# A change to a kernel

A Trainium2 kernel in raw Bass. Each change is traced through the code before it is run; then its result is given, and at the end why.

## The inputs

From the reference program:

~~~python
D_MODEL = 1024
BATCH = 1
SEQ = 1024
DEPTH = 1
CHUNK = 64
HG_HEADS = 4
HG_DK = 128
HG_DV = 128
HG_QK_W = HG_HEADS * HG_DK
HG_V_W = HG_HEADS * HG_DV
ATT_HEADS = 8
ATT_KV_HEADS = 2
ATT_GROUP = ATT_HEADS // ATT_KV_HEADS
ATT_DH = 64
ATT_Q_W = ATT_HEADS * ATT_DH
ATT_KV_W = ATT_KV_HEADS * ATT_DH
WINDOW = 128
WINDOW_CHUNKS = WINDOW // CHUNK
MIX_W = HG_V_W + ATT_Q_W
IN_WIDTHS = (HG_QK_W, HG_QK_W, HG_V_W, HG_V_W, ATT_Q_W, ATT_KV_W, ATT_KV_W)
IN_DIM = sum(IN_WIDTHS)
IN_SPLITS = tuple(sum(IN_WIDTHS[:i + 1]) for i in range(len(IN_WIDTHS) - 1))
N_BUCKETS = 32
MAX_DISTANCE = 128
N_GROUPS = 4
EXPERTS_PER_GROUP = 8
N_EXPERTS = N_GROUPS * EXPERTS_PER_GROUP
TOP_K = 2
D_EXPERT = 512
EXPERT_BLOCK = 256
ALPHA = (2.0 * DEPTH) ** 0.25
BETA = (8.0 * DEPTH) ** -0.25
EPS = 1e-5
kernel_name = "hybrid_hgrn2_swa_sink_hmoe_block"
_drawn_inputs = setup_inputs
def setup_inputs(seed: int = 0) -> dict:
    key = jax.random.key(seed)
    ks = jax.random.split(key, 24)
    L, D = DEPTH, D_MODEL
    def nrm(k, shape, scale):
        return jax.random.normal(k, shape, jnp.float32) * scale
    col_scale = jnp.concatenate([
        jnp.ones((2 * HG_QK_W,), jnp.float32), jnp.full((HG_V_W,), BETA, jnp.float32),
        jnp.ones((HG_V_W + ATT_Q_W + ATT_KV_W,), jnp.float32), jnp.full((ATT_KV_W,), BETA, jnp.float32)])
    return {
        "x": nrm(ks[0], (BATCH, SEQ, D), 1.0),
        "c": nrm(ks[1], (BATCH, D), 1.0),
        "w_in": nrm(ks[2], (L, D, IN_DIM), D ** -0.5) * col_scale,
        "b_in": nrm(ks[3], (L, IN_DIM), 0.02),
        "w_out": nrm(ks[4], (L, MIX_W, D), MIX_W ** -0.5) * BETA,
        "hg_lower": nrm(ks[5], (L + 1, HG_QK_W), 1.0),
        "hg_norm": 1.0 + nrm(ks[6], (L, HG_DV), 0.02),
        "attn_sinks": nrm(ks[7], (L, ATT_HEADS), 0.5),
        "rel_bias": nrm(ks[8], (N_BUCKETS, ATT_HEADS), 0.5),
        "ada_w": nrm(ks[9], (L, D, 6 * D), 0.5 * D ** -0.5),
        "ada_b": nrm(ks[10], (L, 6 * D), 0.02),
        "ln1_g": 1.0 + nrm(ks[11], (L, D), 0.02),
        "ln1_b": nrm(ks[12], (L, D), 0.02),
        "ln2_g": 1.0 + nrm(ks[13], (L, D), 0.02),
        "ln2_b": nrm(ks[14], (L, D), 0.02),
        "w_group": nrm(ks[15], (L, D, N_GROUPS), D ** -0.5),
        "b_group": nrm(ks[16], (L, N_GROUPS), 0.01),
        "w_sub": nrm(ks[17], (L, D, N_EXPERTS), D ** -0.5),
        "b_sub": nrm(ks[18], (L, N_EXPERTS), 0.01),
        "w1": nrm(ks[19], (L, N_EXPERTS, D, D_EXPERT), D ** -0.5),
        "w3": nrm(ks[20], (L, N_EXPERTS, D, D_EXPERT), D ** -0.5) * BETA,
        "w2": nrm(ks[21], (L, N_EXPERTS, D_EXPERT, D), D_EXPERT ** -0.5) * BETA,
    }
def setup_inputs(seed=0):
    import zlib
    import numpy as np
    out = dict(_drawn_inputs(seed))
    spreads = {}
    factors = {'b_in': 8.0,
     'hg_lower': 8.0,
     'hg_norm': 38.069,
     'attn_sinks': 64.0,
     'rel_bias': 8.0,
     'ada_b': 7.154,
     'ln1_g': 7.925,
     'ln1_b': 8.016,
     'ln2_g': 7.618,
     'ln2_b': 7.876,
     'b_group': 64.0,
     'b_sub': 64.0,
     'w_group': 5.041,
     'w_sub': 5.306,
     'w1': 4.964,
     'w3': 4.593,
     'w2': 4.613}
    for name, (base, spread) in spreads.items():
        noise = np.random.default_rng([zlib.crc32(name.encode()), seed]).standard_normal(out[name].shape)
        drawn = base * np.exp(spread * noise) if base else spread * noise
        out[name] = __import__('jax').numpy.asarray(drawn.astype(out[name].dtype))
    for name, factor in factors.items():
        out[name] = (out[name] * factor).astype(out[name].dtype)
    return out
~~~

## The kernel

This version passes the check below. Parts that the changes do not touch are left out, as marked.

~~~python
from contextlib import ExitStack
import numpy as np
import concourse.bass as bass
from concourse import mybir
P = 128
D = 1024
T = 1024
KD = D // P
NT = T // P
CHUNK = 64
HEADS = 4
HALF = 512
UNITS = HEADS * 2
LEVELS = [32, 16, 8, 4, 2, 1]
AH = 8
KVH = 2
GRP = 4
DH = 64
BAND = 192
DIFFS = 320
NE = 32
NG = 4
EPG = 8
DE = 512
MAX_BLOCKS = 48
COLS = MAX_BLOCKS + 2
ALPHA = 2.0 ** 0.25
EPS = 1e-5
NEG = -1.0e30
SLOT = 4096
OUTS = [((1, 1024, 1024), "float32")]
def block_kernel(nc, x, c, w_in, b_in_row, b_in_cols, w_out, hg_lower_cols, hg_norm, attn_sinks, rel_bias,
# ... lines 33 to 35 left out
    ALU, ACT, AX = mybir.AluOpType, mybir.ActivationFunctionType, mybir.AxisListType
    ctx = ExitStack()
    with ctx:
        def sb(name, shape, dt=f32):
            return ctx.enter_context(nc.sbuf_tensor(name, shape, dt))
        def sem(name):
            return ctx.enter_context(nc.semaphore(name))
        ring = sb("ring", [P, 6 * SLOT])
# ... lines 44 to 55 left out
        def slot(s):
            return ring[:, s * SLOT:(s + 1) * SLOT]
# ... lines 58 to 62 left out
        cut = [0]
        def part(n):
            cut[0] += n
            assert cut[0] <= 17792, cut[0]
            return area[:, cut[0] - n:cut[0]]
# ... lines 68 to 80 left out
        cut[0] = hg0
# ... lines 82 to 91 left out
        cut[0] = 0
# ... lines 93 to 102 left out
        before = part(9 * NE).rearrange("p (t e) -> p t e", t=9)
# ... lines 104 to 107 left out
        cut[0] = 0
# ... lines 109 to 113 left out
        yo = [part(D) for _ in range(2)]
        gt2, g2, b2 = part(D), part(D), part(D)
        ya = [ring[:, i * D:(i + 1) * D] for i in range(2)]
        yb = [ring[:, (2 + i) * D:(3 + i) * D] for i in range(2)]
        fo = [ring[:, (4 + i) * D:(5 + i) * D] for i in range(2)]
        at = [0]
        def bit(*shape):
            n = int(np.prod(shape))
            at[0] += n
            assert at[0] <= 1024
            v = small[:, at[0] - n:at[0]]
            if len(shape) == 2:
                v = v.rearrange("p (a b) -> p a b", a=shape[0])
            return v
# ... lines 128 to 158 left out
        blki = sb("blki", [P, 2, NT], i32)
        rowi = sb("rowi", [P, 2, NT], i32)
        addri = sb("addri", [P, 2, NT], i32)
        ebi = sb("ebi", [P, 48], i32)
        npi = sb("npi", [P, 2], i32)
        slot_tok = sb("slot_tok", [P, COLS], i32)
        pick = [sb(f"pick{i}", [P, 1], i32) for i in range(2)]
        ps = ctx.enter_context(nc.psum_tensor("ps", [P, 8 * 512], f32))
        def bank(b, n=1):
            return ps[:, b * 512:(b + n) * 512]
        diffs_d = nc.dram_tensor("diffs_d", [P, AH, DIFFS], f32).ap()
        gates_d = nc.dram_tensor("gates_d", [2, D], f32).ap()
        n2_d = nc.dram_tensor("n2_d", [T, D], f32).ap()
        table_d = nc.dram_tensor("table_d", [P * COLS, 1], i32).ap()
        y_d = nc.dram_tensor("y_d", [(MAX_BLOCKS + 2) * P, D], f32).ap()
        piece_in = [sem(f"piece_in{s}") for s in range(4)]
        consts_in, cols_in, rows_in, x_in = sem("consts_in"), sem("cols_in"), sem("rows_in"), [sem("x_in0"), sem("x_in1")]
        set_up, filled = sem("set_up"), sem("filled")
        cond_e, cond_ready = sem("cond_e"), sem("cond_ready")
        xn_ready, xt_done, xt_evac = sem("xn_ready"), sem("xt_done"), sem("xt_evac")
        ada_summed, mod_done, mod_read, row_out = sem("ada_summed"), sem("mod_done"), sem("mod_read"), sem("row_out")
        lowexp = sem("lowexp")
        rel_rows, trep_done, trep_read, diffs_out, bias_in, bias_ready = (
            sem("rel_rows"), sem("trep_done"), sem("trep_read"), sem("diffs_out"), sem("bias_in"), sem("bias_ready"))
        v_done, v_evac = sem("v_done"), sem("v_evac")
        z_done, z_act, z_dve, z_sig, q_dec = (sem(n) for n in ("z_done", "z_act", "z_dve", "z_sig", "q_dec"))
        var_ready, rstd_ready, rms_ready = sem("var_ready"), sem("rstd_ready"), sem("rms_ready")
        blocks_out, spare_out = sem("blocks_out"), sem("spare_out")
        row_ready, sa_clear = sem("row_ready"), sem("sa_clear")
# ... lines 188 to 199 left out
        w1_in, w3_in, w2_in = ([sem(f"{n}_in{b}") for b in range(2)] for n in ("w1", "w3", "w2"))
        pick_ready = sem("pick_ready")
        xg_in = [sem(f"xg_in{b}") for b in range(2)]
        xg_t, xT_evac, g_done, u2_done, silu_out, hid_ready, ht_done, ht_evac, y_done, y_act, y_dve = (sem(n) for n in (
            "xg_t", "xT_evac", "g_done", "u2_done", "silu_out", "hid_ready", "ht_done", "ht_evac", "y_done",
            "y_act", "y_dve"))
        y_out = [sem(f"y_out{b}") for b in range(2)]
        ya_in, yb_in = [sem("ya_in0"), sem("ya_in1")], [sem("yb_in0"), sem("yb_in1")]
        ys_read, fin_ready, fin_out = sem("ys_read"), sem("fin_ready"), [sem("fin_out0"), sem("fin_out1")]
        fin_rows = sem("fin_rows")
        v_chain, a_chain, p_chain = sem("v_chain"), sem("a_chain"), sem("p_chain")
        held = {0: ["ada0", "hi", "hf", "wo1"], 1: ["ada1", "kv", "hq"],
# ... lines 212 to 214 left out
        W_COL = {"hq": 0, "hf": 512, "hi": 1024, "hg": 1536, "aq": 2048, "kv": 2560}
        Z0 = 10
        Z_ALL = Z0 + 3 * UNITS
        def arrived(eng, name):
            s, n = place[name]
            eng.wait_ge(piece_in[s], 16 * n)
        def view(name, n=512):
            return slot(place[name][0])[:, 0:KD * n].rearrange("p (k f) -> p k f", k=KD)
# ... lines 223 to 226 left out
        def _(sp):
            def load(name, src, dst):
                s, n = place[name]
                sp.dma_start(dst, src).then_inc(piece_in[s], 16)
            def load_ada(n):
                load(f"ada{n}", ada_v[:, :, n * 512:(n + 1) * 512], view(f"ada{n}"))
            def load_z(name, n=512):
                load(name, w_in_v[:, :, W_COL[name]:W_COL[name] + n], view(name, n))
            for n in range(4):
                load_ada(n)
            sp.wait_ge(ada_summed, 1)
            load_z("hi")
            sp.wait_ge(ada_summed, 2)
            load_z("kv", 256)
            for n in range(4, 12):
                sp.wait_ge(ada_summed, n - 1)
                load_ada(n)
            sp.wait_ge(v_done, NT)
            load_z("hf")
            sp.wait_ge(ada_summed, 11)
            load_z("aq")
            sp.wait_ge(z_done, 2)
            load_z("hq")
            sp.wait_ge(ada_summed, 12)
            load_z("hg")
            sp.wait_ge(z_done, Z0)
            load("wo0", w_out[0, 0:512, :].rearrange("(m p) n -> p m n", p=P), slot(2).rearrange("p (m n) -> p m n", m=4))
            sp.wait_ge(z_done, Z_ALL - 2)
            wo1 = slot(0).rearrange("p (m n) -> p m n", m=4)
            for g in range(KVH):
                rows = w_out[0, 512 + g * 256:768 + g * 256, :].rearrange("(j p) n -> p j n", p=DH)
                sp.dma_start(wo1[g * DH:(g + 1) * DH, :, :], rows).then_inc(piece_in[0], 16)
            sp.wait_ge(plan_ready, 1)
            pairs = sp.value_load(npi[0:1, 0:1], min_val=1, max_val=MAX_BLOCKS // 2)
            with sp.Fori(0, pairs) as i:
                for b in range(2):
                    j = i * 2 + b
                    e = sp.value_load(ebi[0:1, bass.ds(j, 1)], min_val=0, max_val=NE - 1)
                    sp.wait_ge(g_done, j + 1)
                    sp.dma_start(slot(3 * b), w1[0][bass.ds(e, 1)].rearrange("o (p k) f -> (o p) (k f)", p=P)).then_inc(w1_in[b], 16)
                    sp.wait_ge(u2_done, j + 1)
                    sp.dma_start(slot(3 * b + 1), w3[0][bass.ds(e, 1)].rearrange("o (p k) f -> (o p) (k f)", p=P)).then_inc(w3_in[b], 16)
                    sp.wait_ge(y_done, j * 2)
                    sp.dma_start(slot(3 * b + 2), w2[0][bass.ds(e, 1)].rearrange("o (p k) f -> (o p) (k f)", p=P)).then_inc(w2_in[b], 16)
        @block.gpsimd
        def _(pool):
            nc.gpsimd.memset(ones[:], 1.0).then_inc(set_up, 1)
            nc.gpsimd.memset(keep[:], 1.0).then_inc(filled, 1)
            nc.gpsimd.memset(slot_tok[:], 0).then_inc(set_up, 1)
            nc.gpsimd.memset(eps, EPS)
            nc.gpsimd.memset(mean[:], 1.0 / P).then_inc(set_up, 1)
            pool.wait_ge(filled, 1)
            nc.gpsimd.memset(keep[:].rearrange("p (c s) -> p c s", s=CHUNK)[:, :, 0:1], 0.0).then_inc(set_up, 1)
            pool.wait_ge(set_up, 4)
            pool.dma_start(table_d.rearrange("(p j) o -> p (j o)", p=P), slot_tok[:]).then_inc(table_out, 16)
            pool.wait_ge(trep_read, AH)
            pool.dma_start(diffs_d, trep).then_inc(diffs_out, 16)
            pool.wait_ge(diffs_out, 16)
            skewed = bass.AP(tensor=diffs_d.tensor, offset=P - 1, ap=[[AH * DIFFS - 1, P], [DIFFS, AH], [1, BAND]])
            pool.dma_start(bias, skewed).then_inc(bias_in, 16)
            for r in range(4):
# ... lines 288 to 291 left out
            for ch in range(2):
                for t in range(NT):
                    nc.gpsimd.indirect_dma_start(
                        out=table_d, out_offset=bass.IndirectOffsetOnAxis(ap=addri[:, ch, t:t + 1], axis=0),
                        in_=tokens[:, t:t + 1], in_offset=None).then_inc(scattered, 16)
            pool.wait_ge(scattered, 16 * 2 * NT)
            pool.dma_start(slot_tok[:], table_d.rearrange("(p j) o -> p (j o)", p=P)).then_inc(table_in, 16)
            pool.wait_ge(table_in, 16)
            for b in range(2):
                pool.wait_ge(n2_out[b], 16 * NT // 2)
            def gather(b):
                nc.gpsimd.indirect_dma_start(
                    out=xg[b], out_offset=None, in_=n2_d,
                    in_offset=bass.IndirectOffsetOnAxis(ap=pick[b][:, 0:1], axis=0)).then_inc(xg_in[b], 16)
            pool.wait_ge(plan_ready, 1)
            pairs = pool.value_load(npi[0:1, 0:1], min_val=1, max_val=MAX_BLOCKS // 2)
            picks = pool.alloc_register("picks")
            pool.reg_mov(picks, 2)
            nc.gpsimd.tensor_copy(pick[0][:], slot_tok[:, 0:1]).then_inc(pick_ready, 1)
            pool.wait_ge(pick_ready, 1)
            gather(0)
            pool.wait_ge(fin_rows, 16 * 3)
            with pool.Fori(pairs, MAX_BLOCKS // 2 + 1) as i:
                for b in range(2):
                    pool.dma_start(y_d[bass.ds((i * 2 + b) * P, P), :], gt2).then_inc(spare_out, 16)
            with pool.Fori(0, pairs) as i:
                for b in range(2):
                    nb = 1 - b
                    j = i * 2 + b
                    pool.wait_ge(xg_t, j)
                    if nb == 0:
                        pool.wait_ge(xg_in[0], i * 16 + 16)
                    else:
                        pool.wait_ge(xg_in[1], i * 16)
                    nc.gpsimd.tensor_copy(pick[nb][:], slot_tok[:, bass.ds(j + 1, 1)]).then_inc(pick_ready, 1)
                    pool.wait_ge(pick_ready, picks)
                    pool.reg_add(picks, picks, 1)
                    gather(nb)
            pool.wait_ge(blocks_out, 1)
            for t in range(NT):
                if t >= 2:
                    pool.wait_ge(ys_read, t - 1)
                for ch, (buf, got) in enumerate(((ya, ya_in), (yb, yb_in))):
                    nc.gpsimd.indirect_dma_start(
                        out=buf[t % 2], out_offset=None, in_=y_d,
                        in_offset=bass.IndirectOffsetOnAxis(ap=sloti[:, ch, t:t + 1], axis=0)).then_inc(got[t % 2], 16)
        @block.scalar
        def _(act):
            n_link = [0]
            def link(ins):
                n_link[0] += 1
                ins.then_inc(a_chain, 1)
                act.wait_ge(a_chain, n_link[0])
            n_norm = [0]
            def root(s):
                n_norm[0] += 1
                act.wait_ge(var_ready, n_norm[0])
                link(nc.scalar.activation(rstd[:, s, :], mv[:, s, 1:2], ACT.Ln, bias=eps))
                nc.scalar.activation(rstd[:, s, :], rstd[:, s, :], ACT.Exp, scale=-0.5).then_inc(rstd_ready, 1)
            def evac_x(t):
                act.wait_ge(xt_done, t + 1)
                for k in range(KD):
                    last = nc.scalar.activation(hT[:, k, t * P:(t + 1) * P],
                                                bank(4 + 2 * (t % 2), 2)[:, k * P:(k + 1) * P], ACT.Identity,
                                                bias=modc[:, 0, k:k + 1], scale=modc[:, 1, k:k + 1])
                last.then_inc(xt_evac, 1)
            def sigmoid(z, col, dst, sem_out):
                act.wait_ge(z_done, z + 1)
                nc.scalar.activation(dst, bank(z % 2), ACT.Exp, bias=nbcols[:, col:col + 1], scale=-1.0).then_inc(z_act, 1)
                act.wait_ge(z_act, z + 1)
                link(nc.scalar.activation(dst, dst, ACT.Ln, bias=ones[:, 0:1]))
                nc.scalar.activation(dst, dst, ACT.Exp, scale=-1.0).then_inc(sem_out, 1)
# ... lines 364 to 400 left out
            for z in range(Z0):
                act.wait_ge(z_done, z + 1)
                half = z % 2
                dst = kT[:, half * HALF:(half + 1) * HALF] if z < 2 else mixT[:, 4 + (z - 2) // 2, half * HALF:(half + 1) * HALF]
                col = 20 if z < 2 else 16 + (z - 2) // 2
                nc.scalar.activation(dst, bank(z % 2), ACT.Identity, bias=bcols[:, col:col + 1]).then_inc(z_act, 1)
            def attn_exp(n):
                act.wait_ge(s_shift, n + 1)
                lo = CHUNK if n < 2 else 0
                v = sa_all[n % 2][:, 64:].rearrange("p (h k) -> p h k", h=GRP)[:, :, lo:]
                nc.scalar.activation(v, v, ACT.Exp)
                nc.scalar.activation(esink[:, n % 2, :], esink[:, n % 2, :], ACT.Exp).then_inc(p_exp, 1)
            def attn_evac(n):
                i, g = n // 2, n % 2
                act.wait_ge(pt_done, n + 1)
                last = nc.scalar.activation(pto, bank(4), ACT.Copy)
                if i:
                    last = nc.scalar.activation(ptp[CHUNK:P, :], bank(5)[CHUNK:P, 0:GRP * CHUNK], ACT.Copy)
                last.then_inc(pt_evac, 1)
            def attn_out(n):
                i, g = n // 2, n % 2
                act.wait_ge(o_done, n + 1)
                nc.scalar.activation(mixT[g * DH:(g + 1) * DH, 4:8, i * P:(i + 1) * P],
                                     bank(4)[g * DH:(g + 1) * DH, :].rearrange("p (j t) -> p j t", j=GRP),
                                     ACT.Copy).then_inc(o_evac, 1)
            def exp_level(u, lv):
                act.wait_ge(e_in, 6 * u + lv + 1)
                nc.scalar.activation(ebuf[lv % 2], ebuf[lv % 2], ACT.Exp).then_inc(e_out, 1)
            act.wait_ge(row_out, 16 * 4)
            for period in range(UNITS + 1):
                u = period - 1
                for part3 in range(3):
# ... lines 433 to 437 left out
                    if u >= 0:
# ... lines 439 to 450 left out
                        elif part3 == 1:
# ... lines 452 to 454 left out
                            nc.scalar.activation(kdT, bank(7), ACT.Copy).then_inc(kdt_evac, 1)
                        else:
                            act.wait_ge(ho_done, u + 1)
                            nc.scalar.activation(sq, bank(6), ACT.Square).then_inc(sq_ready, 1)
# ... lines 459 to 496 left out
            act.wait_ge(rexp_in, 1)
            nc.scalar.activation(gexp, gexp, ACT.Exp).then_inc(rexp_out, 1)
            act.wait_ge(rexp_in, 2)
            nc.scalar.activation(ex, ex, ACT.Exp).then_inc(rexp_out, 1)
            act.wait_ge(plan_ready, 1)
            for dst, src in ((gt2, gates_d[1:2, :]), (g2, ln2_g), (b2, ln2_b)):
                act.dma_start(dst, src.broadcast_to([P, D])).then_inc(fin_rows, 16)
            pairs = act.value_load(npi[0:1, 0:1], min_val=1, max_val=MAX_BLOCKS // 2)
            def evac_block(b, count):
                act.wait_ge(xg_t, count)
                for k in range(KD):
                    last = nc.scalar.activation(xT[b][:, k * P:(k + 1) * P], bank(0, 2)[:, k * P:(k + 1) * P],
                                                ACT.Identity, bias=modc[:, 3, k:k + 1], scale=modc[:, 4, k:k + 1])
                last.then_inc(xT_evac, 1)
            evac_block(0, 1)
            with act.Fori(0, pairs) as i:
                for b in range(2):
                    j = i * 2 + b
                    act.wait_ge(g_done, j + 3)
                    act.wait_ge(hid_ready, j)
                    nc.scalar.activation(sl[b], bank(2), ACT.Silu).then_inc(silu_out, 1)
                    evac_block(1 - b, j + 2)
                    act.wait_ge(y_done, j * 2 + 3)
                    act.wait_ge(y_out[b], i * 16)
                    nc.scalar.activation(yo[b][:, 0:HALF], bank(6), ACT.Copy).then_inc(y_act, 1)
                    act.wait_ge(y_act, j + 1)
                    act.wait_ge(y_dve, j + 1)
                    act.dma_start(y_d[bass.ds(j * P, P), :], yo[b]).then_inc(y_out[b], 16)
            for t in range(NT):
                root(0)
                act.wait_ge(fin_ready, t + 1)
                act.dma_start(out[0, t * P:(t + 1) * P, :], fo[t % 2]).then_inc(fin_out[t % 2], 16)
            for b in range(2):
                act.wait_ge(fin_out[b], 16 * NT // 2)
        @block.vector
        def _(dve):
            n_link = [0]
            def link(ins):
                n_link[0] += 1
                ins.then_inc(v_chain, 1)
                dve.wait_ge(v_chain, n_link[0])
            V = nc.vector
            n_norm = [0]
            def normalise(src, dst, s, done=None):
                V.bn_stats(stats[:, s, 0:6], src[:, 0:512])
                link(V.bn_stats(stats[:, s, 6:12], src[:, 512:1024]))
                V.bn_aggr(mv[:, s, :], stats[:, s, :]).then_inc(var_ready, 1)
                n_norm[0] += 1
                dve.wait_ge(var_ready, n_norm[0])
                dve.wait_ge(rstd_ready, n_norm[0])
                ins = V.tensor_scalar(dst, src, mv[:, s, 0:1], rstd[:, s, :], ALU.subtract, ALU.mult)
                if done is None:
                    link(ins)
                else:
                    ins.then_inc(done, 1)
            def layer_norm1(t):
                dve.wait_ge(x_in[t % 2], 16 * (t // 2 + 1))
                if t >= 2:
                    dve.wait_ge(xt_done, t - 1)
                normalise(xin[t % 2], xn[t % 2], t % 2, xn_ready)
            def ada_sum(n):
                arrived(dve, f"ada{n}")
                if n >= 2:
                    dve.wait_ge(mod_done, n - 1)
                a, w = acc[n % 2], view(f"ada{n}")
                link(V.tensor_scalar(a, w[:, 0, :], cond[:, 0:1], None, ALU.mult))
                for k in range(1, KD):
                    ins = V.scalar_tensor_tensor(a, w[:, k, :], cond[:, k:k + 1], a, ALU.mult, ALU.add)
                    if k < KD - 1:
                        link(ins)
                ins.then_inc(ada_summed, 1)
            def take_row(r):
                dve.wait_ge(mod_done, (5, 6, 11, 12)[r])
                if r:
                    dve.wait_ge(row_out, 16 * r)
                V.tensor_copy(rowbuf, bank(3)).then_inc(row_ready, 1)
# ... lines 573 to 619 left out
            def attn_shift(n):
                i, g = n // 2, n % 2
                lo = CHUNK if i == 0 else 0
                v = sa_all[n % 2][:, 64:].rearrange("p (h k) -> p h k", h=GRP)[:, :, lo:]
                src = bank(2, 2).rearrange("p (h k) -> p h k", h=GRP)[:, :, lo:BAND]
# ... lines 625 to 633 left out
            def attn_divide(n):
                i = n // 2
                lo = CHUNK if i == 0 else 0
                v = sa_all[n % 2][:, 64:].rearrange("p (h k) -> p h k", h=GRP)[:, :, lo:]
                dve.wait_ge(p_exp, n + 1)
                link(V.tensor_reduce(sums[:, n % 2, :], v, AX.X, ALU.add))
                link(V.tensor_tensor(sums[:, n % 2, :], sums[:, n % 2, :], esink[:, n % 2, :], ALU.add))
                link(V.reciprocal(rden[:, n % 2, :], sums[:, n % 2, :]))
                V.tensor_tensor(v, v, rden[:, n % 2, :, None].broadcast_to([P, GRP, BAND - lo]), ALU.mult).then_inc(p_ready, 1)
            def halves(buf, w):
                v = buf.rearrange("p (n two w) -> p n two w", two=2, w=w)
                return v[:, :, 0, :], v[:, :, 1, :]
            def level_exponent(u, lv):
                w = LEVELS[lv]
                lo, hi = halves(bcum, w)
                elo, ehi = halves(ebuf[lv % 2], w)
                ref = lo[:, :, w - 1:w].broadcast_to([P, HALF // (2 * w), w])
                if lv == 1:
                    dve.wait_ge(scanned, u + 1)
                V.tensor_tensor(elo, ref, lo, ALU.subtract)
                V.tensor_tensor(ehi, hi, ref, ALU.subtract).then_inc(e_in, 1)
            def level_factors(u, lv):
                w = LEVELS[lv]
                klo, _ = halves(kbuf, w)
                _, qhi = halves(qbuf[u % 2], w)
                elo, ehi = halves(ebuf[lv % 2], w)
                xlo, xhi = halves(xbuf[lv % 2], w)
                dve.wait_ge(e_out, 6 * u + lv + 1)
                if lv >= 2:
                    dve.wait_ge(gram_done, 7 * u + lv)
                V.tensor_tensor(xlo, klo, elo, ALU.mult)
                V.tensor_tensor(xhi, qhi, ehi, ALU.mult).then_inc(x_ready, 1)
            def take_gram(u, s):
                dve.wait_ge(gram_done, 7 * u + s + 1)
                g = bank(6 + s % 2).rearrange("p (i t) -> p i t", i=4)
                sc = score.rearrange("p (i t) -> p i t", i=4)
                if s == 0:
                    V.tensor_tensor(sc, g, ident[:, None, :].broadcast_to([P, 4, P]), ALU.mult).then_inc(gram_read, 1)
                else:
                    dve.wait_ge(gram_read, 7 * u + s)
                    V.copy_predicated(sc, masks[:, None, s * P:(s + 1) * P].broadcast_to([P, 4, P]), g).then_inc(gram_read, 1)
            for period in range(UNITS + 1):
                u = period - 1
                h, half = u // 2, u % 2
                for part3 in range(3):
# ... lines 679 to 720 left out
                    if u >= 0 and part3 == 2:
                        dve.wait_ge(u_done, u + 1)
                        upd = bank(6, 2).rearrange("p (o c v) -> p c o v", o=2, c=4)
                        if half == 0:
                            link(V.memset(state[:, 0, :], 0.0))
                        else:
                            link(V.tensor_copy(state[:, 0, :], carry))
                        for cc in range(7):
# ... lines 729 to 735 left out
                    if period < UNITS and part3:
                        z = Z0 + n
                        ph, phalf = period // 2, period % 2
                        dst = qbuf[period % 2] if part3 == 1 else mixT[:, ph, phalf * HALF:(phalf + 1) * HALF]
                        col = (0 if part3 == 1 else 12) + ph
                        dve.wait_ge(z_sig, n + 1)
                        V.scalar_tensor_tensor(dst, bank(z % 2), bcols[:, col:col + 1], dst, ALU.add, ALU.mult).then_inc(z_dve, 1)
# ... lines 743 to 818 left out
            link(V.tensor_tensor(blkcmp[0:1], iota48[0:1, :, None].broadcast_to([1, 48, NE]),
                                 bend[0:1, None, :].broadcast_to([1, 48, NE]), ALU.is_ge))
            link(V.tensor_reduce(ebf[0:1], blkcmp[0:1], AX.X, ALU.add))
            link(V.tensor_scalar(ebf[0:1], ebf[0:1], float(NE - 1), None, ALU.min))
            link(V.tensor_copy(ebi[0:1], ebf[0:1]))
            link(V.tensor_scalar(cnt[0:1, 0:1], bend[0:1, NE - 1:NE], 1.0, None, ALU.add))
            link(V.tensor_copy(npi[0:1, 1:2], cnt[0:1, 0:1]))
            link(V.tensor_scalar(npi[0:1, 0:1], npi[0:1, 1:2], 1, None, ALU.arith_shift_right))
            link(V.tensor_copy(cnt[0:1, 1:2], npi[0:1, 0:1]))
            link(V.tensor_scalar(cnt[0:1, 1:2], cnt[0:1, 1:2], -1.0, float(MAX_BLOCKS // 2 + 1), ALU.mult, ALU.add))
            V.tensor_copy(npi[0:1, 1:2], cnt[0:1, 1:2]).then_inc(plan_ready, 1)
            dve.wait_ge(plan_ready, 1)
            pairs = dve.value_load(npi[0:1, 0:1], min_val=1, max_val=MAX_BLOCKS // 2)
            spare = dve.value_load(npi[0:1, 1:2], min_val=1, max_val=MAX_BLOCKS // 2)
            with dve.Fori(0, pairs) as i:
                for b in range(2):
                    j = i * 2 + b
                    dve.wait_ge(u2_done, j + 3)
                    dve.wait_ge(silu_out, j + 1)
                    V.tensor_tensor(hid[b], sl[b], bank(3), ALU.mult).then_inc(hid_ready, 1)
                    dve.wait_ge(ht_done, j + 1)
                    V.tensor_copy(hidT[b], bank(4)).then_inc(ht_evac, 1)
                    dve.wait_ge(y_done, j * 2 + 4)
                    dve.wait_ge(y_out[b], i * 16)
                    V.tensor_copy(yo[b][:, HALF:D], bank(7)).then_inc(y_dve, 1)
            for b in range(2):
                dve.wait_ge(y_out[b], pairs * 16)
            dve.wait_ge(y_done, pairs * 4 + 2)
            dve.wait_ge(xg_in[0], pairs * 16 + 16)
            dve.wait_ge(spare_out, spare * 32)
            V.memset(stats[:, 0, 0:1], 0.0).then_inc(blocks_out, 1)
            dve.wait_ge(fin_rows, 16 * 3)
            for t in range(NT):
                a, b_, f = ya[t % 2], yb[t % 2], fo[t % 2]
                dve.wait_ge(ya_in[t % 2], 16 * (t // 2 + 1))
                dve.wait_ge(yb_in[t % 2], 16 * (t // 2 + 1))
                if t >= 2:
                    dve.wait_ge(fin_out[t % 2], 16 * (t // 2))
                link(V.tensor_scalar(a, a, wa[:, t:t + 1], None, ALU.mult))
                link(V.scalar_tensor_tensor(f, b_, wb[:, t:t + 1], a, ALU.mult, ALU.add))
                V.tensor_tensor(f, f, gt2, ALU.mult).then_inc(ys_read, 1)
                dve.wait_ge(ys_read, t + 1)
                link(V.scalar_tensor_tensor(f, x2[:, t, :], ALPHA, f, ALU.mult, ALU.add))
# ... lines 862 to 865 left out
        def _(pe):
            M = nc.tensor.matmul
            def transposes(src, dst, n, step):
                v = src.rearrange("p (d k) -> p k d", k=step)
                for k in range(n):
                    last = nc.tensor.transpose(dst[:, k * P:(k + 1) * P], v[:, k, :], ident)
                return last
            def transpose_x(t):
                pe.wait_ge(xn_ready, t + 1)
                if t >= 2:
                    pe.wait_ge(xt_evac, t - 1)
                transposes(xn[t % 2], bank(4 + 2 * (t % 2), 2), KD, KD).then_inc(xt_done, 1)
            def reduce_mod(n):
                pe.wait_ge(ada_summed, n + 1)
                kind, half = n // 2, n % 2
                if kind in (2, 5):
# ... lines 882 to 885 left out
                    last = M(bank(3), lhsT=ones[0:1, :], rhs=adarow[0:1, r * 512:(r + 1) * 512], start=False, stop=True)
                else:
                    v = acc[n % 2].rearrange("p (m k) -> p k m", k=KD)
                    for k in range(KD):
# ... lines 890 to 921 left out
            def z_free(z):
                if z >= 2:
                    pe.wait_ge(z_act, z - 1)
                    turn = z - 2 - Z0
                    if turn >= 1:
                        pe.wait_ge(z_dve, 2 * (turn // 3) + turn % 3)
            def z_steps(z, stationary, half, ks):
                for k in ks:
                    last = M(bank(z % 2), lhsT=stationary[:, k], rhs=hT[:, k, half * HALF:(half + 1) * HALF],
                             start=(k == 0), stop=(k == KD - 1))
                if ks[-1] == KD - 1:
                    last.then_inc(z_done, 1)
            for z in range(Z0):
                z_free(z)
                if z < 2:
                    st = view("kv", 256)[:, :, 0:P]
                else:
                    if z == 2:
                        arrived(pe, "aq")
# ... lines 941 to 945 left out
            def attn_scores(n):
                i, g = n // 2, n % 2
                pe.wait_ge(z_act, Z0)
                if n:
                    pe.wait_ge(sa_read, n)
                base, lo = g * DH, (CHUNK if i == 0 else 0)
                for j in range(GRP):
                    last = M(bank(2, 2)[:, j * 256 + lo:j * 256 + BAND],
                             lhsT=mixT[base:base + DH, 4 + j, i * P:(i + 1) * P],
                             rhs=kT[base:base + DH, i * P - CHUNK + lo:(i + 1) * P], start=True, stop=True)
                last.then_inc(s_done, 1)
# ... lines 957 to 969 left out
            def attn_values(n):
                i, g = n // 2, n % 2
                pe.wait_ge(pt_evac, n + 1)
                base = g * DH
                o = bank(4)[base:base + DH, :]
                last = M(o, lhsT=vtok[:, i, 512 + base:512 + base + DH], rhs=pto, start=True, stop=(i == 0))
                if i:
                    last = M(o.rearrange("p (j t) -> p j t", j=GRP)[:, :, 0:CHUNK],
                             lhsT=vtok[CHUNK:P, i - 1, 512 + base:512 + base + DH],
                             rhs=ptp[CHUNK:P, :].rearrange("p (j t) -> p j t", j=GRP), start=False, stop=True)
                last.then_inc(o_done, 1)
            def gram(u, s):
                a, b = (kbuf, qbuf[u % 2]) if s == 0 else (xbuf[(s - 1) % 2],) * 2
                if s == 0:
                    pe.wait_ge(f_ready, u + 1)
                    pe.wait_ge(z_dve, 2 * u + 1)
                else:
                    pe.wait_ge(x_ready, 6 * u + s)
                if s >= 2:
# ... lines 989 to 995 left out
            def decayed_keys(u):
                pe.wait_ge(kd_ready, u + 1)
                pe.wait_ge(gram_read, 7 * u + 6)
                for i in range(4):
                    last = nc.tensor.transpose(bank(7)[:, i * P:(i + 1) * P], kdec[:, i * P:(i + 1) * P], ident)
                last.then_inc(kdt_done, 1)
            def state_updates(u):
                h, half = u // 2, u % 2
                pe.wait_ge(kdt_evac, u + 1)
                pe.wait_ge(gram_read, 7 * u + 7)
                for cc in range(8):
                    i, r = cc // 2, (cc % 2) * CHUNK
                    last = M(bank(6 + cc % 2)[:, i * P:(i + 1) * P], lhsT=kdT[r:r + CHUNK, i * P:(i + 1) * P],
                             rhs=vtok[r:r + CHUNK, half * 4 + i, h * P:(h + 1) * P], start=True, stop=True)
                last.then_inc(u_done, 1)
            def head_product(u):
                h, half = u // 2, u % 2
                pe.wait_ge(st_ready, u + 1)
                pe.wait_ge(q_dec, u + 1)
                for i in range(4):
                    o = bank(6)[:, i * P:(i + 1) * P]
                    M(o, lhsT=vtok[:, half * 4 + i, h * P:(h + 1) * P], rhs=score[:, i * P:(i + 1) * P], start=True, stop=False,
                      skip_group_check=True)
                    for cc in (2 * i, 2 * i + 1):
                        last = M(bank(6)[:, cc * CHUNK:(cc + 1) * CHUNK], lhsT=state[:, cc, :], rhs=qdec[:, cc * CHUNK:(cc + 1) * CHUNK],
                                 start=False, stop=True, skip_group_check=True)
                last.then_inc(ho_done, 1)
            def mean_square(u):
                pe.wait_ge(sq_ready, u + 1)
                M(bank(7), lhsT=mean[:], rhs=sq, start=True, stop=True).then_inc(ms_done, 1)
# ... lines 1026 to 1076 left out
                    pe.wait_ge(mix_read, t - 1)
                for half in range(2):
                    for m in range(8):
                        last = M(bank(2 * (t % 2) + half), lhsT=mixT[:, m, t * P:(t + 1) * P],
                                 rhs=wo[m // 4][:, m % 4, half * HALF:(half + 1) * HALF], start=(m == 0), stop=(m == 7))
                last.then_inc(mix_done, 1)
                if t:
                    route(t - 1)
            route(NT - 1)
            pe.wait_ge(onehots, 1)
            M(bank(0)[:, 0:NT * NE], lhsT=tri, rhs=ohsum, start=True, stop=False)
            M(bank(0)[:, 0:NT * NE], lhsT=ones[:], rhs=before[:, 0:NT, :], start=False, stop=True)
            M(bank(1)[:, 0:NE], lhsT=ones[:], rhs=before[:, NT, :], start=True, stop=True).then_inc(ranked, 1)
            pe.wait_ge(plan_ready, 1)
            for done in (g_done, u2_done, y_done):
                pe.sem_inc(done, 2)
            pairs = pe.value_load(npi[0:1, 0:1], min_val=1, max_val=MAX_BLOCKS // 2)
            pe.wait_ge(xg_in[0], 16)
            transposes(xg[0], bank(0, 2), KD, KD).then_inc(xg_t, 1)
            with pe.Fori(0, pairs) as i:
                for b in range(2):
                    j = i * 2 + b
                    nb = 1 - b
                    w1v, w3v = (slot(3 * b + s).rearrange("p (k f) -> p k f", k=KD) for s in range(2))
                    w2v = slot(3 * b + 2).rearrange("p (k f) -> p k f", k=4)
                    pe.wait_ge(xT_evac, j + 1)
                    pe.wait_ge(silu_out, j)
                    pe.wait_ge(w1_in[b], i * 16 + 16)
                    for k in range(KD):
                        last = M(bank(2), lhsT=xT[b][:, k * P:(k + 1) * P], rhs=w1v[:, k, :], start=(k == 0), stop=(k == KD - 1))
                    last.then_inc(g_done, 1)
                    pe.wait_ge(hid_ready, j)
                    pe.wait_ge(w3_in[b], i * 16 + 16)
                    for k in range(KD):
                        last = M(bank(3), lhsT=xT[b][:, k * P:(k + 1) * P], rhs=w3v[:, k, :], start=(k == 0), stop=(k == KD - 1))
                    last.then_inc(u2_done, 1)
                    pe.wait_ge(xg_in[nb], i * 16 + (16 if b == 0 else 32))
                    transposes(xg[nb], bank(0, 2), KD, KD).then_inc(xg_t, 1)
                    pe.wait_ge(hid_ready, j + 1)
                    transposes(hid[b], bank(4), 4, 4).then_inc(ht_done, 1)
                    pe.wait_ge(ht_evac, j + 1)
                    pe.wait_ge(w2_in[b], i * 16 + 16)
                    pe.wait_ge(y_act, j)
                    for k in range(4):
                        last = M(bank(6), lhsT=hidT[b][:, k * P:(k + 1) * P], rhs=w2v[:, k, 0:HALF], start=(k == 0), stop=(k == 3))
                    last.then_inc(y_done, 1)
                    pe.wait_ge(y_dve, j)
                    for k in range(4):
                        last = M(bank(7), lhsT=hidT[b][:, k * P:(k + 1) * P], rhs=w2v[:, k, HALF:D], start=(k == 0), stop=(k == 3))
                    last.then_inc(y_done, 1)
def constants():
    i = np.arange(P)
    f = np.zeros((P, 2 * P + 56), np.float32)
    f[:, :P] = np.eye(P)
    f[:, P:2 * P] = i[:, None] < i[None, :]
    f[:, 2 * P:2 * P + 48] = np.arange(48)
    f[:, 2 * P + 48:] = np.arange(8) * P
    m = np.zeros((P, 7, P), np.int32)
    for n, w in enumerate(LEVELS):
        m[:, n + 1] = ((i[:, None] // (2 * w) == i[None, :] // (2 * w)) & (i[:, None] % (2 * w) < w)
                       & (i[None, :] % (2 * w) >= w))
# ... lines 1138 to 1145 left out
def kernel(**inputs):
# ... lines 1147 to 1153 left out
    order = np.arange(w_in.shape[2])
# ... lines 1155 to 1167 left out
    for name, a in given.items():
        arrays[f"in_{name}"] = a
        args.append(nc.dram_tensor(f"in_{name}", a.shape, mybir.dt.from_np(a.dtype), kind="ExternalInput").ap())
    args.append(nc.dram_tensor("out_0", OUTS[0][0], mybir.dt.float32, kind="ExternalOutput").ap())
# ... lines 1172 to 1175 left out
~~~

## The check

Each version is built for the chip and then run in the instruction-level simulator with its race detector on. The run must end, and the outputs must be finite and agree with the reference within bounds. A version can fail by a data race, a semaphore race, a deadlock, NaN or inf, wrong values, a read of memory that it has not written, or a refusal by the build. The simulator fills memory that was never written with NaN and refuses most reads of bytes that still belong to an earlier tile.

## Change 1, to the kernel above

~~~diff
--- before.py
+++ after.py
@@ -266,7 +266,7 @@
                     sp.dma_start(slot(3 * b), w1[0][bass.ds(e, 1)].rearrange("o (p k) f -> (o p) (k f)", p=P)).then_inc(w1_in[b], 16)
                     sp.wait_ge(u2_done, j + 1)
                     sp.dma_start(slot(3 * b + 1), w3[0][bass.ds(e, 1)].rearrange("o (p k) f -> (o p) (k f)", p=P)).then_inc(w3_in[b], 16)
-                    sp.wait_ge(y_done, j * 2)
+                    sp.wait_ge(y_done, j * 2 + 1)
                     sp.dma_start(slot(3 * b + 2), w2[0][bass.ds(e, 1)].rearrange("o (p k) f -> (o p) (k f)", p=P)).then_inc(w2_in[b], 16)
         @block.gpsimd
         def _(pool):
@@ -306,27 +306,24 @@
             pool.wait_ge(plan_ready, 1)
             pairs = pool.value_load(npi[0:1, 0:1], min_val=1, max_val=MAX_BLOCKS // 2)
             picks = pool.alloc_register("picks")
-            pool.reg_mov(picks, 2)
-            nc.gpsimd.tensor_copy(pick[0][:], slot_tok[:, 0:1]).then_inc(pick_ready, 1)
-            pool.wait_ge(pick_ready, 1)
-            gather(0)
+            pool.reg_mov(picks, 3)
+            for b in range(2):
+                nc.gpsimd.tensor_copy(pick[b][:], slot_tok[:, b:b + 1]).then_inc(pick_ready, 1)
+                pool.wait_ge(pick_ready, b + 1)
+                gather(b)
             pool.wait_ge(fin_rows, 16 * 3)
             with pool.Fori(pairs, MAX_BLOCKS // 2 + 1) as i:
                 for b in range(2):
                     pool.dma_start(y_d[bass.ds((i * 2 + b) * P, P), :], gt2).then_inc(spare_out, 16)
             with pool.Fori(0, pairs) as i:
                 for b in range(2):
-                    nb = 1 - b
                     j = i * 2 + b
-                    pool.wait_ge(xg_t, j)
-                    if nb == 0:
-                        pool.wait_ge(xg_in[0], i * 16 + 16)
-                    else:
-                        pool.wait_ge(xg_in[1], i * 16)
-                    nc.gpsimd.tensor_copy(pick[nb][:], slot_tok[:, bass.ds(j + 1, 1)]).then_inc(pick_ready, 1)
+                    pool.wait_ge(xg_t, j + 1)
+                    pool.wait_ge(xg_in[b], i * 16 + 16)
+                    nc.gpsimd.tensor_copy(pick[b][:], slot_tok[:, bass.ds(j + 2, 1)]).then_inc(pick_ready, 1)
                     pool.wait_ge(pick_ready, picks)
                     pool.reg_add(picks, picks, 1)
-                    gather(nb)
+                    gather(b)
             pool.wait_ge(blocks_out, 1)
             for t in range(NT):
                 if t >= 2:
@@ -508,19 +505,24 @@
                     last = nc.scalar.activation(xT[b][:, k * P:(k + 1) * P], bank(0, 2)[:, k * P:(k + 1) * P],
                                                 ACT.Identity, bias=modc[:, 3, k:k + 1], scale=modc[:, 4, k:k + 1])
                 last.then_inc(xT_evac, 1)
+            act.wait_ge(fin_rows, 16 * 3)
+            for b in range(2):
+                act.dma_start(y_d[(MAX_BLOCKS + b) * P:(MAX_BLOCKS + b + 1) * P, :], gt2).then_inc(y_out[b], 16)
+            for free in (silu_out, y_act):
+                act.sem_inc(free, 1)
             evac_block(0, 1)
             with act.Fori(0, pairs) as i:
                 for b in range(2):
                     j = i * 2 + b
                     act.wait_ge(g_done, j + 3)
-                    act.wait_ge(hid_ready, j)
+                    act.wait_ge(hid_ready, j + 1)
                     nc.scalar.activation(sl[b], bank(2), ACT.Silu).then_inc(silu_out, 1)
                     evac_block(1 - b, j + 2)
-                    act.wait_ge(y_done, j * 2 + 3)
-                    act.wait_ge(y_out[b], i * 16)
+                    act.wait_ge(y_done, j * 2 + 4)
+                    act.wait_ge(y_out[b], i * 16 + 16)
                     nc.scalar.activation(yo[b][:, 0:HALF], bank(6), ACT.Copy).then_inc(y_act, 1)
-                    act.wait_ge(y_act, j + 1)
-                    act.wait_ge(y_dve, j + 1)
+                    act.wait_ge(y_act, j + 2)
+                    act.wait_ge(y_dve, j + 2)
                     act.dma_start(y_d[bass.ds(j * P, P), :], yo[b]).then_inc(y_out[b], 16)
             for t in range(NT):
                 root(0)
@@ -830,21 +832,24 @@
             dve.wait_ge(plan_ready, 1)
             pairs = dve.value_load(npi[0:1, 0:1], min_val=1, max_val=MAX_BLOCKS // 2)
             spare = dve.value_load(npi[0:1, 1:2], min_val=1, max_val=MAX_BLOCKS // 2)
+            for free in (hid_ready, y_dve):
+                dve.sem_inc(free, 1)
             with dve.Fori(0, pairs) as i:
                 for b in range(2):
                     j = i * 2 + b
                     dve.wait_ge(u2_done, j + 3)
-                    dve.wait_ge(silu_out, j + 1)
+                    dve.wait_ge(silu_out, j + 2)
                     V.tensor_tensor(hid[b], sl[b], bank(3), ALU.mult).then_inc(hid_ready, 1)
                     dve.wait_ge(ht_done, j + 1)
                     V.tensor_copy(hidT[b], bank(4)).then_inc(ht_evac, 1)
-                    dve.wait_ge(y_done, j * 2 + 4)
-                    dve.wait_ge(y_out[b], i * 16)
+                    dve.wait_ge(y_done, j * 2 + 5)
+                    dve.wait_ge(y_out[b], i * 16 + 16)
                     V.tensor_copy(yo[b][:, HALF:D], bank(7)).then_inc(y_dve, 1)
             for b in range(2):
-                dve.wait_ge(y_out[b], pairs * 16)
-            dve.wait_ge(y_done, pairs * 4 + 2)
-            dve.wait_ge(xg_in[0], pairs * 16 + 16)
+                dve.wait_ge(y_out[b], pairs * 16 + 16)
+            dve.wait_ge(y_done, pairs * 4 + 3)
+            for b in range(2):
+                dve.wait_ge(xg_in[b], pairs * 16 + 16)
             dve.wait_ge(spare_out, spare * 32)
             V.memset(stats[:, 0, 0:1], 0.0).then_inc(blocks_out, 1)
             dve.wait_ge(fin_rows, 16 * 3)
@@ -1088,8 +1093,8 @@
             M(bank(0)[:, 0:NT * NE], lhsT=ones[:], rhs=before[:, 0:NT, :], start=False, stop=True)
             M(bank(1)[:, 0:NE], lhsT=ones[:], rhs=before[:, NT, :], start=True, stop=True).then_inc(ranked, 1)
             pe.wait_ge(plan_ready, 1)
-            for done in (g_done, u2_done, y_done):
-                pe.sem_inc(done, 2)
+            for done, n in ((g_done, 2), (u2_done, 2), (y_done, 3)):
+                pe.sem_inc(done, n)
             pairs = pe.value_load(npi[0:1, 0:1], min_val=1, max_val=MAX_BLOCKS // 2)
             pe.wait_ge(xg_in[0], 16)
             transposes(xg[0], bank(0, 2), KD, KD).then_inc(xg_t, 1)
@@ -1100,27 +1105,27 @@
                     w1v, w3v = (slot(3 * b + s).rearrange("p (k f) -> p k f", k=KD) for s in range(2))
                     w2v = slot(3 * b + 2).rearrange("p (k f) -> p k f", k=4)
                     pe.wait_ge(xT_evac, j + 1)
-                    pe.wait_ge(silu_out, j)
+                    pe.wait_ge(silu_out, j + 1)
                     pe.wait_ge(w1_in[b], i * 16 + 16)
                     for k in range(KD):
                         last = M(bank(2), lhsT=xT[b][:, k * P:(k + 1) * P], rhs=w1v[:, k, :], start=(k == 0), stop=(k == KD - 1))
                     last.then_inc(g_done, 1)
-                    pe.wait_ge(hid_ready, j)
+                    pe.wait_ge(hid_ready, j + 1)
                     pe.wait_ge(w3_in[b], i * 16 + 16)
                     for k in range(KD):
                         last = M(bank(3), lhsT=xT[b][:, k * P:(k + 1) * P], rhs=w3v[:, k, :], start=(k == 0), stop=(k == KD - 1))
                     last.then_inc(u2_done, 1)
                     pe.wait_ge(xg_in[nb], i * 16 + (16 if b == 0 else 32))
                     transposes(xg[nb], bank(0, 2), KD, KD).then_inc(xg_t, 1)
-                    pe.wait_ge(hid_ready, j + 1)
+                    pe.wait_ge(hid_ready, j + 2)
                     transposes(hid[b], bank(4), 4, 4).then_inc(ht_done, 1)
                     pe.wait_ge(ht_evac, j + 1)
                     pe.wait_ge(w2_in[b], i * 16 + 16)
-                    pe.wait_ge(y_act, j)
+                    pe.wait_ge(y_act, j + 1)
                     for k in range(4):
                         last = M(bank(6), lhsT=hidT[b][:, k * P:(k + 1) * P], rhs=w2v[:, k, 0:HALF], start=(k == 0), stop=(k == 3))
                     last.then_inc(y_done, 1)
-                    pe.wait_ge(y_dve, j)
+                    pe.wait_ge(y_dve, j + 1)
                     for k in range(4):
                         last = M(bank(7), lhsT=hidT[b][:, k * P:(k + 1) * P], rhs=w2v[:, k, HALF:D], start=(k == 0), stop=(k == 3))
                     last.then_inc(y_done, 1)
~~~

### Trace

1. The diff in order.
   - SP: the `y_done` wait before the w2 load goes from `j * 2` to `j * 2 + 1` (ring slots 2 and 5).
   - Pool prologue: both `pick[b]` and both `gather(b)` now run first, and `picks` starts at 3.
   - Pool loop: it gathers block j+2 into `xg[b]`, waiting `xg_t >= j + 1` and `xg_in[b] >= i * 16 + 16`.
   - ACT prologue: it waits on `fin_rows`, issues two DMAs of `gt2` into `y_d` at block rows `MAX_BLOCKS + b` on `y_out[b]`, and adds 1 to `silu_out` and `y_act`.
   - ACT loop: the waits on `hid_ready`, `y_done`, `y_act` and `y_dve` rise by 1, and the wait on `y_out[b]` rises by 16.
   - DVE: it adds 1 to `hid_ready` and `y_dve`, with matching waits, and the tail waits on both `xg_in`.
   - PE: `y_done` is primed with 3, and the waits on `silu_out`, `hid_ready`, `y_act` and `y_dve` rise by 1.

2. `y_done` on SP and the consumers. PE primes 3 and adds 2 per block. At j=0 SP needs 1, which the primed 3 meets. At j=1 it needs 3, also primed. At j=2 it needs 5 = 3 + 2, so both products of block 0 are finished before slot 2 is overwritten. For general j it needs 2j+1 = 3 + 2(j-1), which is the end of block j-2, the last user of that slot. ACT needs 2j+4 = 3 + 2j + 1, the first half of block j. DVE needs 2j+5, the second half. The tail value is 3 + 2·(2·pairs) = `pairs * 4 + 3`, so nothing is lost or unreachable here.

3. `silu_out` and `hid_ready`. `act.sem_inc(free, 1)` primes 1. PE at j=0 needs `silu_out` 1, and at j=1 needs 2, the Silu of block 0, before `bank(2)` is rewritten. Can the primer and the first Silu meet one wait in either order? The first Silu waits on `g_done >= 3`, which follows PE's wait for 1, and it sits behind the primer on ACT. DVE needs j+2 = 1 + (j+1), the Silu of block j. `hid_ready` behaves alike: the first real increment waits on `u2_done >= 3`. PE needs j+1 before `bank(3)` is rewritten and j+2 before the hid transposes. ACT needs j+1, which is block j-1. These counts all agree.

4. `y_act` and `y_dve`. PE needs `y_act` j+1 before `bank(6)` is rewritten: at j=0 the primer, at j=1 block 0's copy. ACT needs both at j+2 before the store of block j, that is 1 + (j+1). The DVE primer stands before its loop, so it is reachable without anything from ACT's loop.

5. Gather prologue and loop. The two prologue copies give `pick_ready` 1 and 2, each waited on, and the first loop copy waits for `picks` = 3. Trip j=0: `xg_t >= 1` is met by PE's prologue transposes of `xg[0]`, and `xg_in[0] >= 16` says the first gather has landed, so `pick[0]` may change. Block 2 then goes to `xg[0]`. Trip j=1: `xg_t >= 2` is the transposition of `xg[1]`. Trip j=2: `xg_t >= 3` is block 2, and `xg_in[0] >= 32`.
   PE at b=0 reads `xg[1]` after `i * 16 + 16`: at i=0 the prologue gather, at i=1 the gather made at j=1, giving 32. At b=1 it reads `xg[0]` after `i * 16 + 32`, the gather for block 2i+2. The last column read is j+2 = 2·pairs+1, at most 49, and `COLS` is 50. Final counts are 16·(pairs+1) on both semaphores, matching the new tail waits.

6. Does the earlier `gather(1)` touch bytes still in use? The placement of `xg` is in left-out lines. The old gather into `xg[1]` waited only on `xg_t >= 0`, `xg_in[1] >= 0` and `fin_rows` beyond the first gather's waits, and `fin_rows` counts loads into `gt2`, `g2` and `b2`. Nothing printed shows a conflict, though the left-out layout leaves this unproved.

7. `y_out`. The ACT prologue DMAs bring each `y_out[b]` to 16. At i=0 ACT and DVE wait 16 before writing `yo[b]`, and the store brings it to 32. At i=1 they wait 32. Both waits come before the next store is issued, so the Trainium skill's DMA page warning about two transfers in flight on one semaphore does not bite. The tail count is `pairs * 16 + 16`. The source `gt2` is complete, since `act.wait_ge(fin_rows, 16 * 3)` precedes the DMAs.

8. Destination of the ACT prologue DMAs. `y_d[(MAX_BLOCKS + b) * P:(MAX_BLOCKS + b + 1) * P, :]` is rows 6144..6271 for b=0 and 6272..6399 for b=1. The tensor has `(MAX_BLOCKS + 2) * P` = 6400 rows, so they are in bounds. Does anything else write those rows? Pool keeps `with pool.Fori(pairs, MAX_BLOCKS // 2 + 1) as i`, writing `y_d[bass.ds((i * 2 + b) * P, P), :]`. The bound is 25, so the last trip is i=24: b=0 starts at 48·128 = 6144 and b=1 at 49·128 = 6272. These are exactly the same two row blocks. The trip always happens, because `pairs` has `max_val` 24. DVE's `spare` = 25 - pairs, with `spare * 32`, agrees that i=24 is included.

9. Is the pair ordered? Pool reaches its spare loop after `fin_rows >= 48`, with no wait inside the loop and none on `y_out`. ACT issues after the same `fin_rows >= 48`, with no wait on `spare_out`. `fin_rows` is a common predecessor of both sides and orders neither against the other. The only later joins are DVE's tail waits on `y_out` and `spare_out`, before `blocks_out`; they order both writes before the final gathers but not against each other. The Trainium skill's DMA page says transfers are ordered only by a completion semaphore that is waited on before the second is issued, and that nothing orders them across the 16 engines. Here the queues differ too.

10. Could equal contents excuse it? Both copy `gt2`, so the bytes left behind are the same and the values would be right. The accesses are still two unordered writes to the same DRAM bytes. The overlap is independent of the routing data.

11. Other new accesses on `y_d`: the block stores cover blocks 0..2·pairs-1 ≤ 47, disjoint from blocks 48 and 49 and from Pool's range starting at 2·pairs. No deadlock appears: `fin_rows` comes from ACT's own earlier DMAs, and all primers precede the loops that need them.

12. Weighing. The semaphore rebasing and the deeper gather prefetch come out consistent. The fault is the double write of `y_d` blocks 48 and 49 by ACT's priming DMAs and Pool's last spare trip, unordered whatever `pairs` is. A race detector following DRAM accesses should report it around the start of the expert phase, before any value is compared. The forecast is a data race; the remaining doubt is whether same-valued writes at a register-held address are flagged.

Verdict before the run: it fails with a data race (chance of passing: 7 in 100).

### Result

The version failed with a data race.

~~~text
RaceCondition: Single-core race (core 0)
WRITE(y_d) without proper synchronization with prior op WRITE(y_d) that updates y_out0 to 16, but this WRITE only waited on y_out0 >= 0. Both are SDMA packets (numbered per (queue, engine) ring, over the whole run, in the order their producers registered them): prior is packets on HWDGE queue of Activation (qActDynamicHW) engines 0,1,2,3,4,5,6,7,8,9,10,11,12,13,14,15 (#51 on engine 0); current is packets on SWDGE queue 0 (qPoolDynamic) engines 0,1,2,3,4,5,6,7,8,9,10,11,12,13,14,15 (#38 on engine 0): different DMA queues, and nothing but a waited semaphore orders packets across queues. Remedy:  [cut]
Prior Instruction I-1249 : ACT DMACopy wait:S[fin_rows]>=48 out=[dt.float32@y_d_set+6291456:[[1024, 128], [1, 1024]]] in=[dt.float32@area_set+9216:[[17792, 128], [1, 1024]]] queue=qActDynamicHW mode=Copy oob_is_err=True cce_op=AluOpType.bypass single_packet=False ant_dge_precooked=True  update:S[y_out0]+=16
Current Instruction I-279 :  PL DMACopy out=[dt.float32@y_d_set:R[Pool_tmp_277][[1024, 128], [1, 1024]], R64[Pool_bcreg1_lo:Pool_bcreg1_hi]] in=[dt.float32@area_set+9216:[[17792, 128], [1, 1024]], R64[Pool_bcreg1_lo:Pool_bcreg1_hi]] queue=qPoolDynamic mode=Copy oob_is_err=True cce_op=AluOpType.bypass single_packet=False ant_dge_precooked=False  update:S[spare_out]+=16
~~~

## Trying a fix

Step 9 found it. The prior I-1249 is ACT's b=0 `gt2` DMA: offset 6291456 is row 6144 of `y_d`, raising `y_out0` to 16. Current I-279 is Pool's spare DMA, which waited on no `y_out`. Pool must wait for both primers; the message's remedy is cut.

~~~diff
--- before.py
+++ after.py
@@ -313,4 +313,6 @@
                 gather(b)
             pool.wait_ge(fin_rows, 16 * 3)
+            for b in range(2):
+                pool.wait_ge(y_out[b], 16)
             with pool.Fori(pairs, MAX_BLOCKS // 2 + 1) as i:
                 for b in range(2):
~~~

Both primers land before Pool issues any spare DMA, so blocks 48 and 49 are written in order. No cycle arises: ACT issues them after its own `fin_rows` loads. Later `y_out[b]` increments follow ACT's wait for 16, so they are ordered after the counted ones. No total changes. The main risk is a second fault in the deeper gather pipeline, hidden until now; the recount in steps 2 to 5 makes that unlikely. Chance of passing: 88 in 100.

The patched version passed the check.

The run confirms the patch in the simulator; it was not run on a chip. It cures the fault by ordering the two writes, but gives up the overlap of ACT's primers with Pool's spare stores: both waits stand before the loop, so trips below i=24 are held too, along with Pool's later gathers. "Pool must wait for both primers" is too strong: a separate destination for the primers would also do. Both writes carry the same `gt2`, so the patch removes the reported race without changing the bytes that `y_d` ends with.

## Why change 1 failed

The deciding rule is in the message and in the Trainium skill's DMA page: only a waited completion semaphore orders DMAs across queues. Before the change Pool alone wrote blocks 48 and 49, so no order was needed.

By the code, a chip would likely not be harmed. Both DMAs copy the same completed `gt2`, and DVE waits for both `y_out` and `spare_out` before `blocks_out` releases the final gathers, so either order leaves the same bytes (not run).

The trace in hindsight. The forecast before the failing run was right. Steps 8 and 9 decided it and hold; step 10 rightly noted that the bytes agree.

Step 6 is false in "waited only on `xg_t >= 0`, `xg_in[1] >= 0` and `fin_rows`": the old gather into `xg[1]` also waited for `pick_ready` 2. That changes nothing in the verdict. The same step rested on the left-out placement of `xg`; the patched version leaves the earlier gather in place and passes in the simulator.

The result settles step 12's doubt: same-valued writes are flagged even with one address in a register.

To carry over. When a priming DMA is added only for its semaphore count, compare its destination with every other read or write of that tensor, each loop's last trip included, and find an order through a waited completion between any two that overlap. Equal source data may spare the result but does not satisfy the race detector.
